# A change to a kernel

A Trainium2 kernel in Tile. Each change is traced through the code before it is run; then its result is given, and at the end why.

## The inputs

From the reference program:

~~~python
D_MODEL = 1024
BATCH = 1
SEQ = 256
DEPTH = 2
D_FF = 2816
EPS = 1e-6
Q_BLOCK = 128
NEG_INF = -1e30
MLA_HEADS = 8
MLA_NOPE_DIM = 64
MLA_ROPE_DIM = 32
MLA_V_DIM = 64
MLA_Q_RANK = 256
MLA_KV_RANK = 128
ROPE_BASE = 10000.0
DIFF_HEADS = 8
DIFF_HEAD_DIM = 32
POOL_WINDOWS = (2, 4, 8, 16)
POOL_GROUP = 128
POOL_WIDTH = POOL_GROUP * len(POOL_WINDOWS)
N_BRANCH = 3
BRANCH_WIDTH = 512
DIFF_QK = DIFF_HEADS * 2 * DIFF_HEAD_DIM
DIFF_V = DIFF_HEADS * 2 * DIFF_HEAD_DIM
GATE_WIDTH = N_BRANCH * D_MODEL
IN_SPLITS = (MLA_Q_RANK, MLA_KV_RANK, MLA_ROPE_DIM, DIFF_QK, DIFF_QK, DIFF_V, POOL_WIDTH, GATE_WIDTH)
IN_WIDTH = sum(IN_SPLITS)
HEAD_DIM = 64
D_PLE = 256
ATTN_Q_HEADS = 8
ATTN_KV_HEADS = 2
ATTN_GROUP = ATTN_Q_HEADS // ATTN_KV_HEADS
WINDOW = 128
ROPE_THETA = 500000.0
ROPE_DIM = HEAD_DIM // 4
MLSTM_HEADS = 4
MLSTM_CHUNK = 64
MLSTM_CONV = 4
GATE_CAP = 15.0
RWKV_HEADS = 4
RWKV_W_RANK = 64
RWKV_A_RANK = 64
RWKV_G_RANK = 128
RWKV_GN_EPS = 64e-5
def setup_inputs(seed=0):
    out = dict(first_inputs(seed))
    for name, value in second_inputs(seed + 1).items():
        if name != "x":
            out[name + "_2"] = value
    return out
def setup_inputs(seed=0):
    import zlib
    import numpy as np
    out = dict(_drawn_inputs(seed))
    spreads = {}
    factors = {'ffn1_norm': 2.886,
     'mla_q_norm': 8.0,
     'mla_kv_norm': 7.595,
     'diff_subln': 3.265,
     'pool_b': 3.71,
     'ffn2_norm': 3.968,
     'attn_sinks_2': 4.088,
     'mlstm_i_bias_2': 64.0,
     'rwkv_k_k_2': 34.408,
     'rwkv_ln_b_2': 8.0,
     'ln_ffn2_post_2': 3.016,
     'ln_ple_pre_2': 4.111}
    for name, (base, spread) in spreads.items():
        noise = np.random.default_rng([zlib.crc32(name.encode()), seed]).standard_normal(out[name].shape)
        drawn = base * np.exp(spread * noise) if base else spread * noise
        out[name] = __import__('jax').numpy.asarray(drawn.astype(out[name].dtype))
    for name, factor in factors.items():
        out[name] = (out[name] * factor).astype(out[name].dtype)
    return out
~~~

## The kernel

This version passes the check below. Parts that the changes do not touch are left out, as marked.

~~~python
import math
from contextlib import ExitStack, contextmanager
import numpy as np
import concourse.bass as bass
from concourse import mybir
F32 = mybir.dt.float32
F32R = mybir.dt.float32r
I32 = mybir.dt.int32
BF16 = mybir.dt.bfloat16
BF16_NP = mybir.dt.np(BF16)
AF = mybir.ActivationFunctionType
ALU = mybir.AluOpType
AX = mybir.AxisListType
PSUM = bass.MemoryType.PSUM
P = 128
T = 256
# ... lines 17 to 23 left out
EPS = 1e-6
# ... lines 25 to 31 left out
def _kchunks(w, nk):
    K, N = w.shape
    a = w.reshape(K // (P * nk), nk, P, N).transpose(0, 2, 1, 3)
    return np.ascontiguousarray(a).reshape(K // (P * nk), P, nk * N)
def _vec_names():
# ... lines 37 to 41 left out
    for l in range(DEPTH):
        out += [(f"b_{n}_{l}", 8) for n in ("f1i", "f1o", "mxi", "mxo", "f2i", "f2o", "pli", "plo", "mu")]
        out += [(f"b_{n}_{l}", 2) for n in ("w0", "a0", "kk", "ka", "rk", "lnw", "lnb", "mn")]
        out += [(f"b_cv_{l}", 16), (f"b_ib_{l}", 1), (f"b_fb_{l}", 1)]
    return out
def _const_names():
    return [("ident", 128), ("ones", 128), ("rot", 128),
            ("rot2", 128), ("icnt", 64), ("m4", 4), ("m2", 2), ("invf1", 1),
            ("invf2", 1)]
def _mask_names():
    return [("cz", 256), ("sw", 256), ("lz", 256), ("bd", 128), ("mk4", 512), ("mx1", 128), ("ms", 640), ("rst", 256)]
# ... lines 53 to 58 left out
def layout(inp):
# ... lines 60 to 111 left out
    for l in range(DEPTH):
        for n, k in (("f1i", "ln_ffn1_pre"), ("f1o", "ln_ffn1_post"), ("mxi", "ln_mix_pre"), ("mxo", "ln_mix_post"),
# ... lines 114 to 116 left out
            v[f"b_{n}_{l}"] = _cols(b[k][l])
# ... lines 118 to 133 left out
    d["vec"] = np.ascontiguousarray(np.concatenate([v[n] for n, _ in _vec_names()], axis=1))
# ... lines 135 to 154 left out
    m["mk4"] = np.concatenate([up * bd, inc * bd, up * bd, inc * bd], axis=1)
    m["mx1"] = ((p[:, None] + 1 == p[None, :]) & (p[:, None] % 2 == 0)).astype(np.float32)
    ms = []
    for z in (2, 4, 8, 16, 32):
        r, q = p[:, None] // z, p[None, :] // z
        ms.append(((r == q + 1) & (q % 2 == 0)).astype(np.float32))
# ... lines 161 to 171 left out
    c["m4"] = (p[:, None] // 32 == np.arange(4)[None]).astype(np.float32)
    c["m2"] = (p[:, None] // 64 == np.arange(2)[None]).astype(np.float32)
# ... lines 174 to 176 left out
    d["cst"] = np.ascontiguousarray(
        np.concatenate([np.asarray(c[n], np.float32) for n, _ in _const_names()], axis=1))
    d["msk"] = np.ascontiguousarray(
        np.concatenate([np.asarray(m[n]) for n, _ in _mask_names()], axis=1).astype(BF16_NP))
    return d
def two(b):
    return b.rearrange("p (a t) -> p a t", a=2)
def four(b):
    return b.rearrange("p (a t) -> p a t", a=4)
def bc(x, n):
    return x.unsqueeze(1).to_broadcast([x.shape[0], n, x.shape[1]])
class Net:
# ... lines 189 to 213 left out
    def phase(s, name, sb, ps):
        s.n += 1
        with s.tc.tile_pool(name=f"{name}_{s.n}", bufs=1, reuse_waits="tile") as a, \
# ... lines 217 to 221 left out
    def tile(s, shape, tag, dt=F32):
        s.n += 1
        pool, bufs = s.tags[tag]
        return pool.tile(shape, dt, tag=tag, name=f"{tag}_{s.n}", bufs=bufs)
    def t2(s, tag, dt=F32):
        return s.tile([P, 2, T], tag, dt)
    def ps(s, tag):
        return s.tile([P, 512], tag)
# ... lines 230 to 232 left out
    def c(s, name, lo=0, hi=None):
        o, w = s.coff[name]
        return s.cst[:, o + lo:o + (w if hi is None else hi)]
    def m(s, name, lo=0, hi=None):
        o, w = s.moff[name]
        return s.msk[:, o + lo:o + (w if hi is None else hi)]
    def fetch(s, out, ap):
        s.tc.keep_in_program_order(s.nc.sync.dma_start(out=out, in_=ap))
    def weights(s, aps, n=CH, parts=4, tags=("wh", "wl")):
# ... lines 242 to 244 left out
        for i in range(np_):
            for ap, n in zip(aps, ns):
                m = n // np_
                raws.append(s.tile([P, 1024], "raw"))
                s.fetch(raws[-1][:, :m], ap[:, i * m:(i + 1) * m])
        out = [Weight(n // parts) for n in ns]
        for i in range(parts):
            for j, w in enumerate(out):
# ... lines 253 to 256 left out
                w.parts.append((hi, lo))
# ... lines 258 to 276 left out
        s.nc.tensor.matmul(bank, lhsT=hi, rhs=a.rearrange("p a t -> p (a t)"), start=start, stop=False, skip_group_check=True)
        s.nc.tensor.matmul(bank[:, :T], lhsT=lo, rhs=a[:, 0], start=False, stop=stop, skip_group_check=True)
    def join(s, out, banks):
        for i, b in enumerate(banks):
            t = s.tile([P, T], "jn")
            s.nc.scalar.activation(t, b[:, T:], AF.Copy)
            s.nc.vector.tensor_tensor(out[:, i], b[:, :T], t, op=ALU.add)
    def gemm2(s, aps, act, tags, ws=None):
        ws = ws or s.weights(aps)
        bs = [[s.ps(t) for t in tags[2 * i:2 * i + 2]] for i in range(len(ws))]
        def tile(k, w, b):
            for j in range(2):
                s.mm2(b[j], w, k * T + j * P, act[k], k == 0, k == 7)
        if len(ws) > 1:
            for k in range(6):
                for w, b in zip(ws, bs):
                    tile(k, w, b)
            for w, b in zip(ws, bs):
                tile(6, w, b)
                tile(7, w, b)
        else:
            for j in range(2):
                for k in range(8):
                    s.mm2(bs[0][j], ws[0], k * T + j * P, act[k], k == 0, k == 7)
        return bs
# ... lines 302 to 306 left out
    def gemm(s, aps, act, tags=("mm", "mm", "mm"), width=256, ws=None, mid=None):
        ws = ws or s.weights(aps, 8 * width)
        bs = [s.ps(t) for _, t in zip(ws, tags)]
        def tile(k, w, b):
            width = w.m * len(w.parts) // 8
            for j in range(-(-width // P)):
                m = min(P, width - j * P)
                s.mm3(b[:m, j * T:(j + 1) * T], w, k * width + j * P, m, act[k], k == 0 and j == 0, k == 7)
        for k in range(6):
            for w, b in zip(ws, bs):
# ... lines 317 to 319 left out
        for w, b in zip(ws, bs):
            tile(6, w, b)
            tile(7, w, b)
        return bs
# ... lines 324 to 347 left out
    def warm(s, tag, n):
        b = s.ps(tag)
        for _ in range(n):
            s.chain(s.nc.tensor.matmul(b[:, :T].rearrange("p (a t) -> p a t", a=2), lhsT=s.zero, rhs=bc(s.zero, 2), start=True, stop=True))
    def spread(s, r, scale=1.0, tag="rb"):
        o = s.tile([P, T], tag)
        s.nc.scalar.activation(o, s.spread_ps(r), AF.Copy, scale=scale)
        return o
    def split(s, hi, lo, src, gain=None, pin=lambda i: i):
        nc = s.nc
        if gain is None:
            pin(nc.scalar.activation(hi, src, AF.Copy))
            pin(nc.vector.tensor_tensor(lo, src, hi.bitcast(F32), op=ALU.subtract))
        else:
            pin(nc.scalar.activation(hi, src, AF.Copy if isinstance(gain, float) else AF.Identity, scale=gain))
# ... lines 363 to 383 left out
        a.s, a.tag, a.per, a.ts = s, tag, per, {}
# ... lines 385 to 400 left out
    def tile(n, k, pin=lambda i: i):
        if n.gain:
            a = n.act[k]
            n.s.split(a[:, 0], a[:, 1], n.s.x[:, k], n.s.v(n.gain, k), pin)
# ... lines 405 to 421 left out
class Final(Norm):
# ... lines 423 to 425 left out
        n.both = s.tile([P, 8], "both")
        s.nc.vector.tensor_tensor(n.both, s.v(fin, 0, 8), s.v(gain, 0, 8), op=ALU.mult)
    def tile(n, k, pin=lambda i: i):
        a = n.act[k]
        n.s.split(a[:, 0], a[:, 1], n.s.x[:, k], n.both[:, k:k + 1], pin)
    def squares(n, b):
# ... lines 432 to 434 left out
        for i in range(2):
            s.nc.scalar.activation(sq[:, i], s.x[:, 2 * b + i], AF.Square, scale=s.v(n.fin, 2 * b + i))
# ... lines 437 to 456 left out
class Post:
# ... lines 458 to 469 left out
    def scale(p, o, bank):
# ... lines 471 to 473 left out
        s.chain(s.nc.scalar.activation(p.yg[o // 2][:, o % 2], bank[:, o % 2], AF.Copy, scale=s.v(p.gain, o)))
    def step(p, o, bank, late=False):
        s = p.s
        nc = s.nc
        if o in (6, 7):
            p.sq[o] = s.tile([P, T], "csum")
            s.chain(nc.scalar.activation(p.sq[o], bank[:, o % 2], AF.Square))
            p.held.append((o, bank))
# ... lines 482 to 485 left out
        if not late and (o < 2 or o in (6, 7)):
            for x in p.held:
                p.scale(*x)
# ... lines 489 to 501 left out
    def finish(p, eps, half, nxt, out=None):
# ... lines 503 to 519 left out
        def mul(k, n):
            y = p.yg[k // 2][:, k % 2:k % 2 + n]
            s.chain(nc.vector.tensor_tensor(y, y, bc(rb, n), op=ALU.mult))
# ... lines 523 to 542 left out
def ffn(s, nrm, wg, wu, wd, evac, ws=None, ahead=None, pre=None, mid=None):
# ... lines 544 to 547 left out
    def down(j, h, last):
        w, = s.weights([wd[j]], tags=("dh", "dl") if last else ("wh", "wl"))
        if last:
            ready.append(ahead and ahead())
        if not acc:
            acc.extend(s.ps("acc") for _ in range(4))
        order = [(kk, o) for o in Post.ORDER for kk in range(2)] if last else [(kk, o) for kk in range(2) for o in range(8)]
        for kk, o in order:
# ... lines 556 to 558 left out
            if last and kk == 1:
                evac(o, two(acc[o // 2]))
# ... lines 561 to 567 left out
    for j in range(NG):
# ... lines 569 to 582 left out
        nc.vector.tensor_tensor(ga, ga, bc(rb, 2), op=ALU.mult)
# ... lines 584 to 600 left out
def ffn_a(s, nrm, l, f, nxt, ws=None, ahead=None, pre=None, mid=None):
    nc, A = s.nc, s.A
    with s.phase("fa", dict(t=2, **FFN_SB), FFN_PS):
        rh = []
        def evac(o, bank):
            if o % 2 == 0:
                return
            if not rh:
                rh.append(s.spread(nrm.r, 0.5))
            t = s.t2("t")
            nc.vector.tensor_tensor(t, bank, bc(rh[0], 2), op=ALU.mult)
# ... lines 612 to 619 left out
    pi_ = s.tile([P, T], "row", I32)
    nc.scalar.dma_start(out=pi_, in_=pos_ap.to_broadcast([P, T]))
    ang, k, r = s.tile([P, T], "row"), s.tile([P, T], "row"), s.tile([P, T], "row")
# ... lines 623 to 641 left out
def distances(s, pos_ap):
    nc = s.nc
    pk, pq = s.tile([P, T], "row", I32), s.tile([P, 2], "posq", I32)
    nc.scalar.dma_start(out=pk, in_=pos_ap.to_broadcast([P, T]))
    nc.scalar.dma_start(out=pq, in_=pos_ap.rearrange("o (h p) -> (o p) h", p=P))
    hk, lk = s.tile([P, T], "row"), s.tile([P, T], "row")
    hq, lq = s.tile([P, 2], "v2"), s.tile([P, 2], "r2")
    for src, hi, lo in ((pk, hk, lk), (pq, hq, lq)):
        sh = s.tile([P, T], "row", I32)[:, :src.shape[1]]
# ... lines 651 to 654 left out
    dm = s.tile([P, 384], "dist")
    for h, o in ((1, slice(0, 256)), (0, slice(256, 384))):
        ks = slice(0, 256) if h else slice(0, 128)
        t = s.tile([P, T], "row")[:, ks]
# ... lines 659 to 661 left out
        nc.vector.scalar_tensor_tensor(dm[:, o], s.m("cz", 0 if h else P, 256), -1e3, t, op0=ALU.mult, op1=ALU.add)
    return dm
SMX = dict(mx=3, sm=3, rs=3)
def softmax_rows(s, sc):
    nc = s.nc
    mx, sm, rs = s.tile([P, 2], "mx"), s.tile([P, 2], "sm"), s.tile([P, 2], "rs")
    nc.vector.tensor_reduce(mx, sc, axis=AX.X, op=ALU.max, negate=True)
    for i in range(2):
        nc.scalar.activation(sc[:, i], sc[:, i], AF.Exp, bias=mx[:, i:i + 1], accum_out=sm[:, i:i + 1])
    nc.vector.reciprocal(rs, sm)
    return rs
def transposed(s, blocks):
# ... lines 674 to 678 left out
    nc.scalar.activation(t, b[:, :len(blocks) * P], AF.Copy)
# ... lines 680 to 685 left out
def mix_a(s, nrm, l, nxt, ws, ahead):
    with s.phase("ma", dict(th=6, y=2, qk=4, cc=4, sc=3, pT=2, qm=2, lam=3, o8=2, **SMX),
                 dict(S=2, PT=2, O=1)):
        return _mix_a(s, nrm, l, nxt, ws, ahead)
def _mix_a(s, nrm, l, nxt, ws, ahead):
# ... lines 691 to 693 left out
    bq, bk, bp = s.gemm(None, act, ("mm", "mm", "S"), ws=ws)
    rb = s.spread(nrm.r)
    r2 = bc(rb, 2)
    cq = s.t2("sc")
    nc.vector.tensor_tensor(cq, two(bq), r2, op=ALU.mult)
    ckv, kr = s.tile([P, T], "row"), s.tile([32, T], "row")
# ... lines 700 to 704 left out
    cka = s.t2("qm", F32R)
    s.split(cka[:, 0], cka[:, 1], ckv, s.v(f"a_kvn_{l}"))
    sq = s.t2("sc")
    nc.scalar.activation(sq, cq, AF.Square)
    sq1 = s.tile([P, T], "row")
    nc.vector.tensor_tensor(sq1, sq[:, 0], sq[:, 1], op=ALU.add)
    rq, _ = s.rstd(s.colsum(sq1), 2, 256 / 96, 96 * EPS)
    sq2 = s.tile([P, T], "row")
    nc.scalar.activation(sq2, ckv, AF.Square)
    rk, _ = s.rstd(s.colsum(sq2), 2, P)
    rkb = s.spread(rk)
    pin = s.tile([P, 4, T], "th")
    for j in range(2):
        b = s.gemm([A["a_win"][l, 7]], act)[0] if j else bp
        nc.vector.tensor_tensor(pin[:, 2 * j:2 * j + 2], two(b), r2, op=ALU.mult)
# ... lines 720 to 722 left out
    for c in range(3):
        b = s.ps("S")
# ... lines 725 to 728 left out
        if c < 2:
            for j in range(2):
                for e in range(2):
                    nc.scalar.activation(qT[4 * c + 2 * j + e][:64], b[e * 64:e * 64 + 64, j * T:(j + 1) * T], AF.Copy)
        else:
            qr = s.t2("sc")
            nc.scalar.activation(qr, two(b), AF.Copy)
            br = s.ps("PT")
            nc.tensor.matmul(br, lhsT=s.c("rot"), rhs=qr.rearrange("p a t -> p (a t)"), start=True, stop=True)
            qs = s.t2("sc")
            nc.vector.tensor_tensor(qs, two(br), bc(sin, 2), op=ALU.mult)
            nc.vector.tensor_tensor(qr, qr, bc(cos, 2), op=ALU.mult)
            nc.vector.tensor_tensor(qr, qr, qs, op=ALU.add)
            for h in range(8):
                nc.scalar.activation(qT[h][64:96], qr[32 * (h % 4):32 * (h % 4) + 32, h // 4], AF.Copy)
    bkr = s.ps("PT")
    nc.tensor.matmul(bkr[:32, :T], lhsT=s.c("rot")[:32, :32], rhs=kr, start=True, stop=True)
    ks = s.tile([32, T], "row")
# ... lines 747 to 749 left out
    for t in (kT.quad(0), kT.quad(1)):
        nc.scalar.activation(t[64:96], bc(kr, 4), AF.Copy)
    wkv, = s.weights([A["a_wukv"][l]], 1024, 2)
    for c in range(2):
        b = s.ps("S")
# ... lines 755 to 762 left out
    for h in range(2):
        b = s.ps("S")
        s.mm3t(b, wkv, 512, 512, cka, h, True, True)
        nc.scalar.activation(vm[:, h], b, AF.Copy, scale=rk[:, h:h + 1])
# ... lines 767 to 769 left out
    pq = Act(s, 4, "th", 2)
    cur = pin
    for st in range(4):
        sh = 1 << st
        dst = aa[st % 2]
        nc.vector.tensor_tensor(dst[:, st:, sh:], cur[:, st:, sh:], cur[:, st:, :T - sh], op=ALU.add)
        nc.vector.tensor_copy(dst[:, st:, :sh], cur[:, st:, :sh])
        m = s.tile([P, T], "row")
        nc.vector.scalar_tensor_tensor(m[:, 16:], dst[:, st, 16:], 0.5 / sh, pin[:, st, 16:], op0=ALU.mult, op1=ALU.subtract)
        nc.vector.tensor_tensor(m[:, :16], dst[:, st, :16], s.c("icnt", 16 * st, 16 * st + 16), op=ALU.mult)
        nc.vector.tensor_tensor(m[:, :16], m[:, :16], pin[:, st, :16], op=ALU.subtract)
        s.split(pq[st][:, 0], pq[st][:, 1], m)
        cur = dst
    for c in range(2):
        b = s.ps("S")
        for j in range(2):
            g = 2 * c + j
            s.mm3(b[:, j * T:(j + 1) * T], wp, g * P, P, pq[g], j == 0, True)
        for j in range(2):
            g = 2 * c + j
            y = s.tile([P, T], "row")
            nc.vector.tensor_scalar(y, b[:, j * T:(j + 1) * T], s.v(f"a_pb_{l}", g), s.v(f"a_ps_{l}", g),
                                    op0=ALU.add, op1=ALU.mult)
            s.split(yp[g][:, 0], yp[g][:, 1], y)
    dqk = Wide(s, 8, "cc")
    vd = []
    def proj(j):
        if j < 4:
            b, = s.gemm([A["a_win"][l, j]], act)
            nc.vector.scalar_tensor_tensor(dqk.pair(j), two(b), 32 ** -0.5 if j < 2 else 1.0, r2, op0=ALU.mult, op1=ALU.mult)
        else:
            if not vd:
                vd.append(s.tile([P, 2, 512], "cc"))
            b = s.gemm_t(A["a_win"][l, j], act)
            for h in range(2):
                nc.scalar.activation(vd[0][:, h, (j - 4) * T:(j - 3) * T], b[:, h * T:(h + 1) * T], AF.Copy,
                                     scale=nrm.r[:, h:h + 1])
    th = Wide(s, 24, "th")
    def gate(i):
        b, = s.gemm([A["a_win"][l, 8 + i]], act)
        g = th.pair(i)
        nc.vector.tensor_tensor(g, two(b), r2, op=ALU.mult)
        nc.scalar.activation(g, g, AF.Tanh, scale=0.5)
    def mla(qt):
        nk = P * (qt + 1)
        ob = s.ps("O")
        for pr in range(4):
            b = s.ps("S")
            for e in range(2):
                nc.tensor.matmul(b[:, e * nk:(e + 1) * nk], lhsT=qT[2 * pr + e][:96, qt * P:(qt + 1) * P],
                                 rhs=kT[2 * pr + e][:96, :nk], start=True, stop=True)
            sc = s.tile([P, 2, nk], "sc")
            nc.vector.scalar_tensor_tensor(sc, two(b[:, :2 * nk]), rq[:, qt:qt + 1], bc(s.m("cz", 0 if qt else P, 256), 2),
                                           op0=ALU.mult, op1=ALU.add)
            rs = softmax_rows(s, sc)
            for e in range(2):
                nc.vector.tensor_scalar(sc[:, e], sc[:, e], rs[:, e:e + 1], None, op0=ALU.mult)
            pt = transposed(s, [sc[:, e, j * P:(j + 1) * P] for e in range(2) for j in range(qt + 1)])
            for e in range(2):
                hd = 2 * pr + e
                for j in range(qt + 1):
                    i = e * (qt + 1) + j
                    nc.tensor.matmul(ob[e * 64:e * 64 + 64, pr * P:(pr + 1) * P], lhsT=vm[:, j, hd * 64:hd * 64 + 64],
                                     rhs=pt[:, i * P:(i + 1) * P], start=j == 0, stop=j == qt, skip_group_check=True)
            if pr == 3:
                ts = slice(qt * P, (qt + 1) * P)
                hi, lo = ym.halves(0, 4)
                s.split(hi[:, :, ts], lo[:, :, ts], four(ob))
            yield
    lv = s.v(f"a_lam_{l}", 0, 4)
    lp, le, nlam = (s.tile([P, 2], "lam") for _ in range(3))
    nc.vector.tensor_tensor(lp[:32], lv[:32, 0:2], lv[:32, 2:4], op=ALU.mult)
    lb = s.ps("st")
    nc.tensor.matmul(lb[:, :2], lhsT=s.c("ones")[:32], rhs=lp[:32], start=True, stop=True)
    nc.scalar.activation(le, lb[:, :2], AF.Exp)
    nc.vector.tensor_tensor(nlam[:, 0:1], le[:, 1:2], le[:, 0:1], op=ALU.subtract)
    nc.vector.tensor_scalar(nlam[:, 0:1], nlam[:, 0:1], lam0, None, op0=ALU.subtract)
    nc.vector.tensor_scalar(nlam[:, 1:2], s.v(f"a_sub_{l}"), 1.0 - lam0, None, op0=ALU.mult)
    def diff(qt):
        nk = P * (qt + 1)
# ... lines 850 to 866 stand in the diff
                nc.vector.scalar_tensor_tensor(sc[:, 0], sc[:, 0], rs[:, 0:1], sc[:, 1], op0=ALU.mult, op1=ALU.add)
                pt = transposed(s, [sc[:, 0, i * P:(i + 1) * P] for i in range(qt + 1)])
                for i in range(qt + 1):
                    nc.tensor.matmul(ob[:, hd * 64:hd * 64 + 64], lhsT=pt[:, i * P:(i + 1) * P],
                                     rhs=vd[0][:, i, hd * 64:hd * 64 + 64], start=i == 0, stop=i == qt, skip_group_check=True)
                if hd == 7:
                    o3 = ob.rearrange("p (a d) -> p a d", a=8)
                    o = s.tile([P, 8, 64], "qm")
                    nc.scalar.activation(o, o3, AF.Square)
                    ss = s.tile([P, 8], "o8")
                    nc.vector.tensor_reduce(ss, o, axis=AX.X, op=ALU.add)
                    r, _ = s.rstd(ss, 8, 64, tv="o8", tr="o8")
                    nc.vector.tensor_tensor(o, o3, r.unsqueeze(2).to_broadcast([P, 8, 64]), op=ALU.mult)
                    tb = s.ps("PT")
                    of = o.rearrange("p a d -> p (a d)")
                    for i in range(4):
                        nc.tensor.transpose(tb[:, i * P:(i + 1) * P], of[:, i * P:(i + 1) * P], s.c("ident"))
                    ts = slice(qt * P, (qt + 1) * P)
                    for i in range(2):
                        hi, lo = yd.pair(i)
                        s.split(hi[:, :, ts], lo[:, :, ts], four(tb)[:, 2 * i:2 * i + 2], nlam[:, 1:2])
                yield
    def items():
        yield from mla(1)
        yield from mla(0)
        yield from diff(1)
        yield from diff(0)
    it = items()
    for j in range(6):
        proj(j)
        next(it)
    for i in range(12):
        gate(i)
        for _ in range(2 if i < 6 else 1):
            next(it, None)
    for _ in it:
        pass
    ma = Act(s, 8)
    mg = Wide(s, 8, "qk")
    for n, y in ((2, yp), (0, ym), (1, yd)):
        for hf in range(2):
            w, = s.weights([A["a_wbr"][l, hf * 3 + n]])
            bs = [s.ps("S" if hf else "mm"), s.ps("S" if hf else "mm")]
            for k in range(4):
                for o in range(4):
                    s.mm3(bs[o // 2][:, (o % 2) * T:(o % 2 + 1) * T], w, k * 512 + o * P, P,
                          y[k], k == 0 and o % 2 == 0, k == 3)
            for i in range(2):
                g, m = th.pair(4 * n + 2 * hf + i), mg.pair(2 * hf + i)
                if n == 2:
                    nc.vector.scalar_tensor_tensor(m, g, 1.0, two(bs[i]), op0=ALU.add, op1=ALU.mult)
                else:
                    t = s.t2("sc")
                    nc.vector.scalar_tensor_tensor(t, g, 1.0, two(bs[i]), op0=ALU.add, op1=ALU.mult)
                    nc.vector.tensor_tensor(m, m, t, op=ALU.add)
                if n == 1:
                    s.split(*ma.pair(2 * hf + i), m, 0.5)
    def add(b, ps):
        xs = s.x[:, 2 * b:2 * b + 2]
        nc.vector.tensor_tensor(xs, xs, two(ps), op=ALU.add)
        nxt.step(b)
    b0, b1 = s.gemm([A["a_wout"][l, 0], A["a_wout"][l, 1]], ma)
    add(0, b0)
    add(1, b1)
    ws = [s.weights([A["a_wout"][l, j]]) for j in (2, 3)]
    ready = ahead()
    for j in (2, 3):
        b, = s.gemm(None, ma, ("S",), ws=ws[j - 2])
        add(j, b)
    nxt.finish()
    return ready
def rwkv(s, nrm, l, rb, first, wrk, yh, yl):
    nc, A = s.nc, s.A
    act, r2 = nrm.act, bc(rb, 2)
    U = Wide(s, 8, "ra")
    def shift(j, b):
        u, d = s.t2("ud"), s.t2("ud")
        nc.vector.tensor_tensor(u, two(b), r2, op=ALU.mult)
        nc.vector.tensor_tensor(d[:, :, 1:], u[:, :, :T - 1], u[:, :, 1:], op=ALU.subtract)
        nc.vector.tensor_scalar(d[:, :, 0:1], u[:, :, 0:1], -1.0, None, op0=ALU.mult)
        for i in range(2):
            nc.vector.scalar_tensor_tensor(U[2 * j + i], d[:, i], s.v(f"b_mu_{l}", 2 * j + i), u[:, i], op0=ALU.mult, op1=ALU.add)
    half, omk, gam = s.tile([P, 4], "half"), s.tile([P, 2], "omk"), s.tile([P, 2, 4], "gam")
    nc.vector.tensor_scalar(half[:, 0:2], s.v(f"b_w0_{l}", 0, 2), 0.5, None, op0=ALU.mult)
    nc.vector.tensor_scalar(half[:, 2:4], s.v(f"b_a0_{l}", 0, 2), 0.5, None, op0=ALU.mult)
    nc.vector.tensor_scalar(omk, s.v(f"b_ka_{l}", 0, 2), -1.0, 1.0, op0=ALU.mult, op1=ALU.add)
    b3, b1, b0 = first
    shift(3, b3)
    tw, sg = s.tile([P, T], "row"), s.tile([P, T], "sg")
    nc.scalar.activation(tw[:64], U[6][:64], AF.Tanh)
    nc.scalar.activation(tw[64:], U[6][64:], AF.Copy)
    nc.scalar.activation(sg, U[7], AF.Tanh, scale=0.5)
    nc.vector.tensor_scalar(sg, sg, 1.0, None, op0=ALU.add)
    yield
    bw, ba = s.ps("rw"), s.ps("rw")
    for b, o in ((bw, 0), (ba, 256)):
        for j in range(2):
            nc.tensor.matmul(b[:, j * T:(j + 1) * T], lhsT=wrk[:, o + j * P:o + (j + 1) * P], rhs=tw, start=True, stop=True)
    lw, a = s.t2("el"), s.t2("el")
    for j in range(2):
        nc.scalar.activation(lw[:, j], bw[:, j * T:(j + 1) * T], AF.Tanh, bias=half[:, j:j + 1], scale=0.5)
        nc.scalar.activation(a[:, j], ba[:, j * T:(j + 1) * T], AF.Tanh, bias=half[:, 2 + j:3 + j], scale=0.5)
    cdec = -0.5 * math.exp(-0.5)
    nc.vector.tensor_scalar(lw, lw, 1.0, cdec, op0=ALU.add, op1=ALU.mult)
    nc.vector.tensor_scalar(a, a, 1.0, 0.5, op0=ALU.add, op1=ALU.mult)
    LE = s.tile([P, 2, 2, T], "ra")
    L, E = LE[:, 0], LE[:, 1]
    for j in range(2):
        nc.vector.tensor_tensor_scan(L[:, j], s.m("rst"), lw[:, j], 0.0, op0=ALU.mult, op1=ALU.add)
    nc.scalar.activation(E, L, AF.Exp)
    Ei, Ep = s.t2("el"), s.t2("el")
    nc.scalar.activation(Ei, L, AF.Exp, scale=-1.0)
    ep4, l4, e4 = (x.rearrange("p a (c t) -> p a c t", c=4) for x in (Ep, L, E))
    nc.vector.memset(ep4[:, :, :, 0:1], 1.0)
    for j in range(2):
        nc.scalar.activation(ep4[:, j, :, 1:], l4[:, j, :, :63], AF.Exp)
    nc.vector.tensor_copy(gam.unsqueeze(3), e4[:, :, :, 63:64])
    yield
    shift(1, b1)
    b2, = s.gemm([A["b_win_r"][l, 2]], act)
    k3 = U.pair(1)
    sq, kk = s.t2("el"), s.t2("el")
    for j in range(2):
        kc = s.v(f"b_kk_{l}", j)
        nc.scalar.activation(sq[:, j], U[2 + j], AF.Square, scale=kc)
        nc.vector.tensor_scalar(kk[:, j], U[2 + j], kc, None, op0=ALU.mult)
    bs = s.ps("st")
    for h in range(2):
        for j in range(2):
            nc.tensor.matmul(bs[:, (2 * h + j) * 2:(2 * h + j) * 2 + 2], lhsT=sq[:, j, h * P:(h + 1) * P], rhs=s.c("m2"),
                             start=True, stop=True)
    v8, rn = s.tile([P, 8], "t8"), s.tile([P, 8], "t8")
    nc.vector.tensor_scalar(v8, bs[:, :8], 1e-24, None, op0=ALU.max)
    nc.gpsimd.tensor_tensor(rn, v8, s.mhalf[:, :8], op=ALU.pow)
    yield
    bn = s.ps("rw")
    rx = s.tile([P, 8, 64], "ud")
    nc.vector.tensor_copy(rx, rn.unsqueeze(2).to_broadcast([P, 8, 64]))
    rxf = rx.rearrange("p a d -> p (a d)")
    for j in range(2):
        for h in range(2):
            q = (2 * h + j) * 2
            nc.tensor.matmul(bn[:, j * T + h * P:j * T + (h + 1) * P],
                             lhsT=rxf[:, q * 64:(q + 2) * 64], rhs=s.c("ident"), start=True, stop=True)
    k2 = s.t2("el")
    for j in range(2):
        nc.vector.tensor_scalar(k2[:, j], a[:, j], s.v(f"b_ka_{l}", j), omk[:, j:j + 1], op0=ALU.mult, op1=ALU.add)
    nc.vector.tensor_tensor(k2, k2, k3, op=ALU.mult)
    nc.vector.tensor_tensor(kk, kk, two(bn), op=ALU.mult)
    AR, BK = s.tile([P, 4, 2, P], "rp"), s.tile([P, 2, 2, T], "ra")
    v4 = lambda x: x.rearrange("p a (h t) -> p (a h) t", h=2)
    nc.vector.scalar_tensor_tensor(AR[:, :, 0], v4(kk), -1.0, v4(Ep), op0=ALU.mult, op1=ALU.mult)
# ... lines 1019 to 1027 stand in the diff
    yield
    bon = s.tile([P, 2, 2, T], "rp")
    for j in range(2):
        nc.vector.scalar_tensor_tensor(bon[:, 0, j], U[j], s.v(f"b_rk_{l}", j), k2[:, j], op0=ALU.mult, op1=ALU.mult)
    bb = s.ps("rw")
    bdf = s.tile([P, P], "bdf")
    nc.vector.tensor_copy(bdf, s.m("bd"))
    nc.tensor.matmul(bb, lhsT=bdf, rhs=bon[:, 0].rearrange("p a t -> p (a t)"), start=True, stop=True)
    nc.vector.tensor_tensor(bon[:, 0], two(bb), U.pair(2), op=ALU.mult)
    bg = s.ps("rw")
    for j in range(2):
        nc.tensor.matmul(bg[:, j * T:(j + 1) * T], lhsT=wrk[:, 512 + j * P:512 + (j + 1) * P], rhs=sg, start=True, stop=True)
    nc.scalar.activation(bon[:, 1], two(bg), AF.Copy, scale=0.5)
    for j in range(2):
        nc.scalar.activation(bon[:, 0, j], bon[:, 0, j], AF.Identity, bias=s.v(f"b_lnb_{l}", j))
    yield
    def tok(dst, f):
        b = s.ps("rw")
        for h in range(2):
            for j in range(2):
                nc.tensor.transpose(b[:, (2 * h + j) * P:(2 * h + j + 1) * P], f(j, h), s.c("ident"))
        nc.scalar.activation(dst, two(b), AF.Copy)
    tA, tV = s.tile([P, 2, 2, T], "rp"), s.tile([P, 2, 2, T], "rp")
    Bt, Kt, At, Vt = tA[:, 0], tA[:, 1], tV[:, 0], tV[:, 1]
    hs = lambda h: slice(h * P, (h + 1) * P)
# ... lines 1053 to 1067 stand in the diff
    tok(Kt, lambda j, h: BK[:, 1, j, hs(h)])
    tok(Bt, lambda j, h: BK[:, 0, j, hs(h)])
    X, T_, Z = (s.tile([P, 8, P], "ra") for _ in range(3))
    for h in range(2):
        for i in range(2):
            o = slice(4 * h + 2 * i, 4 * h + 2 * i + 2)
            nc.vector.tensor_tensor(X[:, o], un[2 * h + i][:, :, T:T + P], bc(s.m("mx1"), 2), op=ALU.mult)
        o = slice(4 * h, 4 * h + 4)
        nc.vector.tensor_tensor(X[:, o], X[:, o], nb4(s.c("ident")), op=ALU.add)
        b = s.ps("rw")
        for i in range(4):
            nc.tensor.transpose(b[:, i * P:(i + 1) * P], X[:, 4 * h + i], s.c("ident"))
        nc.scalar.activation(T_[:, o], four(b), AF.Copy)
    yield
    tok(At, lambda j, h: AR[:, 2 * j + h, 0])
    tok(Vt, lambda j, h: U[4 + j][:, hs(h)])
    for st in range(5):
        for h in range(2):
            o = slice(4 * h, 4 * h + 4)
            b = s.ps("rw")
            for i in range(4):
                u = 4 * h + i
                nc.tensor.matmul(b[:, i * P:(i + 1) * P], lhsT=unit(u, 2), rhs=T_[:, u], start=True, stop=True)
            nc.vector.tensor_tensor(Z[:, o], four(b), nb4(s.m("ms", st * P, (st + 1) * P)), op=ALU.mult)
        yield
        for h in range(2):
            o = slice(4 * h, 4 * h + 4)
            if st < 4:
                b = s.ps("rw")
                for i in range(4):
                    u = 4 * h + i
                    nc.tensor.matmul(b[:, i * P:(i + 1) * P], lhsT=X[:, u], rhs=Z[:, u], start=True, stop=True)
                nc.vector.tensor_tensor(T_[:, o], T_[:, o], four(b), op=ALU.add)
            b = s.ps("rw")
            for i in range(4):
                u = 4 * h + i
                nc.tensor.matmul(b[:, i * P:(i + 1) * P], lhsT=Z[:, u], rhs=X[:, u], start=True, stop=True)
            nc.vector.tensor_tensor(X[:, o], X[:, o], four(b), op=ALU.add)
        yield
    MV = s.t2("el")
    b = s.ps("rw")
    for u in range(8):
        h, c = u // 4, u % 4
        nc.tensor.matmul(b[:, u * 64:u * 64 + 64], lhsT=unit(u, 0), rhs=Vt[:, h, c * 64:c * 64 + 64], start=True, stop=True)
    nc.scalar.activation(MV, two(b), AF.Copy)
    TA = s.tile([P, 4, P], "el")
    b = s.ps("rw")
    for u in range(8):
        h, j, e, c = u // 4, (u % 4) // 2, u % 2, u % 4
        nc.tensor.matmul(b[e * 64:e * 64 + 64, (2 * h + j) * P:(2 * h + j + 1) * P], lhsT=At[:, h, c * 64:c * 64 + 64],
                         rhs=X[:, u], start=True, stop=True, skip_group_check=True)
    nc.scalar.activation(TA, four(b), AF.Copy)
    yield
    ub, yb = s.ps("rw"), s.ps("rw")
    for b, lf, rf in ((ub, lambda u: X[:, u], MV), (yb, lambda u: unit(u, 1), Vt)):
        for u in range(8):
            h, c = u // 4, u % 4
            nc.tensor.matmul(b[:, u * 64:u * 64 + 64], lhsT=lf(u), rhs=rf[:, h, c * 64:c * 64 + 64],
                             start=u == 0, stop=False, skip_group_check=True)
    def norm(h):
        y4 = yb.rearrange("p (a d) -> p a d", a=8)[:, 4 * h:4 * h + 4]
        b4 = lambda x: x.unsqueeze(2).to_broadcast([P, 4, 64])
        mu, ss = s.tile([P, 4], "t8"), s.tile([P, 4], "t8")
        nc.vector.tensor_reduce(mu, y4, axis=AX.X, op=ALU.add)
        nc.vector.tensor_scalar(mu, mu, 1.0 / 64, None, op0=ALU.mult)
        yc, sq = s.tile([P, 4, 64], "el"), s.tile([P, 4, 64], "el")
        nc.vector.tensor_tensor(yc, y4, b4(mu), op=ALU.subtract)
        nc.scalar.activation(sq, yc, AF.Square)
        nc.vector.tensor_reduce(ss, sq, axis=AX.X, op=ALU.add)
        rg, _ = s.rstd(ss, 4, 64, 64e-5, "t8", "t8")
        nc.vector.tensor_tensor(yc, yc, b4(rg), op=ALU.mult)
        yield
        ycf = yc.rearrange("p a d -> p (a d)")
        b = s.ps("rw")
        for j in range(2):
            nc.tensor.transpose(b[:, j * P:(j + 1) * P], ycf[:, j * P:(j + 1) * P], s.c("ident"))
        o = s.tile([P, 2, P], "el")
        for j in range(2):
            nc.vector.scalar_tensor_tensor(o[:, j], b[:, j * P:(j + 1) * P], s.v(f"b_lnw_{l}", j), bon[:, 0, j, hs(h)],
                                           op0=ALU.mult, op1=ALU.add)
        nc.vector.tensor_tensor(o, o, bon[:, 1, :, hs(h)], op=ALU.mult)
        s.split(yh[:, :, hs(h)], yl[:, :, hs(h)], o)
    Us = s.t2("el")
    S = None
    s.mark = {}
    for c in range(4):
        h, rs = c // 2, slice((c % 2) * 64, (c % 2) * 64 + 64)
        if S is not None:
            for j in range(2):
                o = slice(h * T + j * P, h * T + (j + 1) * P)
                ins = nc.tensor.matmul(ub[rs, o], lhsT=TA[:, 2 * h + j, rs], rhs=S[:, j], start=False, stop=True, skip_group_check=True)
            s.mark[f"ub{c}"] = ins.ins
        nc.scalar.activation(Us[rs, h], ub[rs, h * T:(h + 1) * T], AF.Copy)
        if S is not None:
            for j in range(2):
                o = slice(h * T + j * P, h * T + (j + 1) * P)
                nc.tensor.matmul(yb[rs, o], lhsT=AR[:, 2 * j + h, 1, rs], rhs=S[:, j], start=False, stop=False, skip_group_check=True)
        if c < 3:
            sb = s.ps("st")
            for j in range(2):
                o = slice(j * P, (j + 1) * P)
                nc.tensor.matmul(sb[:, o], lhsT=Kt[rs, h, o], rhs=Vt[rs, h, o], start=j == 0, stop=False, skip_group_check=True)
            for j in range(2):
                o = slice(j * P, (j + 1) * P)
# ... lines 1172 to 1174 left out
            for j in range(2):
                g = gam[:, j, c:c + 1]
                nc.vector.scalar_tensor_tensor(S1[:, j], sb[:, j * P:(j + 1) * P], g, s.m("bd"), op0=ALU.mult, op1=ALU.mult)
                if S is not None:
                    nc.vector.scalar_tensor_tensor(S1[:, j], S[:, j], g, S1[:, j], op0=ALU.mult, op1=ALU.add)
            S = S1
# ... lines 1181 to 1186 left out
        if c == 2:
            for _ in norm(0):
# ... lines 1189 to 1194 left out
def mlstm(s, nrm, l, rb, wif, yh, yl):
    nc, A = s.nc, s.A
    act, r2 = nrm.act, bc(rb, 2)
    b, = s.gemm(None, act, ws=wif)
    gi, gf, one = (s.tile([4, T], "row") for _ in range(3))
# ... lines 1200 to 1204 left out
    nc.scalar.activation(gi, gi, AF.Tanh, bias=bi[:4, 0:1], scale=1.0 / 15)
    nc.scalar.activation(gf, gf, AF.Tanh, bias=bi[:4, 1:2], scale=1.0 / 15)
    nc.scalar.activation(gf, gf, AF.Exp, scale=-15.0)
    nc.scalar.activation(gf, gf, AF.Ln, bias=1.0)
    nc.vector.memset(one, 1.0)
    G, M = s.tile([4, T], "row"), s.tile([4, T], "row")
    nc.vector.tensor_tensor_scan(G, one, gf, 0.0, op0=ALU.mult, op1=ALU.subtract)
    nc.vector.scalar_tensor_tensor(gi, gi, 15.0, G, op0=ALU.mult, op1=ALU.subtract)
    nc.vector.tensor_tensor_scan(M, one, gi, NEG, op0=ALU.mult, op1=ALU.max)
# ... lines 1214 to 1221 left out
    nc.scalar.activation(cm[:, 0:8], bt[:, 0:8], AF.Copy)
    nc.scalar.activation(cm[:, 8:16], bt[:, 8:16], AF.Exp)
    qk = s.tile([P, 4, T], "att")
    for c in range(2):
        b, = s.gemm([A["b_win_m"][l, c]], act)
        x, t = s.t2("sc"), s.t2("sc")
        nc.vector.tensor_tensor(x, two(b), r2, op=ALU.mult)
        for i in range(2):
            cv = lambda j: s.v(f"b_cv_{l}", 4 * j + 2 * c + i)
            o = qk[:, 2 * c + i]
            nc.scalar.activation(o, x[:, i], AF.Copy, scale=cv(3))
# ... lines 1233 to 1236 left out
        nc.scalar.activation(t, o, AF.Tanh, scale=0.5)
        nc.vector.scalar_tensor_tensor(o, t, 1.0, o, op0=ALU.add, op1=ALU.mult)
        yield
    qm = s.tile([P, 2, 2, T], "att")
    for e in range(2):
        nc.scalar.activation(qm[:, e], qk[:, 0:2], AF.Copy, scale=s.c("m2", e, e + 1))
# ... lines 1243 to 1245 left out
    for h in range(2):
        nc.scalar.activation(va[:, h, :, 0:64], b[:, h * T:(h + 1) * T].rearrange("p (a d) -> p a d", a=4), AF.Copy,
                             scale=nrm.r[:, h:h + 1])
# ... lines 1249 to 1251 left out
    nc.vector.tensor_tensor(so, two(bo), r2, op=ALU.mult)
    nc.scalar.activation(so, so, AF.Tanh, scale=0.5)
# ... lines 1254 to 1256 left out
    for hd in range(4):
        j, e = hd // 2, hd % 2
        bm = s.ps("PT")
        nc.tensor.matmul(bm[:, :T], lhsT=s.c("ident")[:4, hd:hd + 1].to_broadcast([4, P]), rhs=M[:4], start=True, stop=True)
        wm = s.tile([P, 384], "sc")
        nc.vector.scalar_tensor_tensor(wm[:, :T], s.m("lz"), NEG, bm[:, :T], op0=ALU.mult, op1=ALU.add)
        nc.vector.scalar_tensor_tensor(wm[:, T:], s.m("lz", 0, P), NEG, bm[:, P:T], op0=ALU.mult, op1=ALU.add)
        nc.scalar.activation(wm[:, :T], wm[:, :T], AF.Exp, bias=cm[:, hd:hd + 1])
        nc.scalar.activation(wm[:, T:], wm[:, T:], AF.Exp, bias=cm[:, 4 + hd:5 + hd])
        b = s.ps("S")
        nc.tensor.matmul(b[:, :T], lhsT=qk[:, 2 + j, :P], rhs=qm[:, e, j], start=True, stop=True)
        nc.tensor.matmul(b[:, T:T + P], lhsT=qk[:, 2 + j, P:], rhs=qm[:, e, j, P:], start=True, stop=True)
# ... lines 1269 to 1271 left out
        o0, o1 = (slice((2 * h + e) * 65, (2 * h + e) * 65 + 65) for h in range(2))
        nc.tensor.matmul(nb[:, o0], lhsT=wm[:, 0:P], rhs=va[:, 0, hd], start=True, stop=True, skip_group_check=True)
        nc.tensor.matmul(nb[:, o1], lhsT=wm[:, P:T], rhs=va[:, 0, hd], start=True, stop=False, skip_group_check=True)
        nc.tensor.matmul(nb[:, o1], lhsT=wm[:, T:], rhs=va[:, 1, hd], start=False, stop=True, skip_group_check=True)
        if e == 1:
            nc.scalar.activation(nu[:, :, 2 * j:2 * j + 2], nb[:, :260].rearrange("p (h a d) -> p h a d", h=2, a=2), AF.Copy)
# ... lines 1278 to 1281 left out
    q8 = s.tile([P, 8, 64], "sc")
# ... lines 1283 to 1290 left out
    rr, _ = s.rstd(ss, 8, 64, EPS, "t8", "t8")
    nc.vector.tensor_tensor(rr, rr, de, op=ALU.mult)
    h8 = s.tile([P, 8, 64], "sc")
# ... lines 1294 to 1300 left out
    nc.vector.scalar_tensor_tensor(so, so, 1.0, two(b), op0=ALU.add, op1=ALU.mult)
# ... lines 1302 to 1306 left out
def swa(s, nrm, l, rb, yh, yl):
    nc, A = s.nc, s.A
    act, r2 = nrm.act, bc(rb, 2)
# ... lines 1310 to 1312 left out
    def rope(x, n):
        b = s.ps("PT")
        nc.tensor.matmul(b[:, :n * T], lhsT=s.c("rot2"), rhs=x.rearrange("p a t -> p (a t)"), start=True, stop=True)
        t = s.tile([P, n, T], "sc")
        nc.vector.tensor_tensor(t, b[:, :n * T].rearrange("p (a t) -> p a t", a=n), bc(sin, n), op=ALU.mult)
        nc.vector.tensor_tensor(x, x, bc(cos, n), op=ALU.mult)
        nc.vector.tensor_tensor(x, x, t, op=ALU.add)
    b, = s.gemm([A["b_win_akv"][l]], act)
    kv = s.t2("sc")
    nc.vector.tensor_tensor(kv, two(b), r2, op=ALU.mult)
    bv = s.ps("S")
# ... lines 1324 to 1326 left out
    nc.scalar.activation(vt, bv[:, :T].rearrange("p (a t) -> p a t", a=2), AF.Copy)
    rope(kv[:, 0:1], 1)
    km = s.t2("km")
    for e in range(2):
        nc.vector.tensor_scalar(km[:, e], kv[:, 0], s.c("m2", e, e + 1), None, op0=ALU.mult)
    yield
    q = s.tile([P, 4, T], "att")
    for c in range(2):
        b, = s.gemm([A["b_win_aq"][l, c]], act)
        nc.vector.scalar_tensor_tensor(q[:, 2 * c:2 * c + 2], two(b), 0.125, r2, op0=ALU.mult, op1=ALU.mult)
        rope(q[:, 2 * c:2 * c + 2], 2)
        yield
    for qt in (1, 0):
        nk = P * (qt + 1)
        ob = s.ps("O")
        for i in range(4):
            b = s.ps("S")
            for e in range(2):
                nc.tensor.matmul(b[:, e * nk:(e + 1) * nk], lhsT=q[:, i, qt * P:(qt + 1) * P], rhs=km[:, e, :nk],
                                 start=True, stop=True)
            sc = s.tile([P, 2, nk], "sc")
            nc.vector.scalar_tensor_tensor(sc, bc(s.m("sw", 0 if qt else P, 256), 2), NEG, two(b[:, :2 * nk]),
                                           op0=ALU.mult, op1=ALU.add)
            mx, sm, es, rs = (s.tile([P, 2], "t8") for _ in range(4))
            sk2 = sk[:, 2 * i:2 * i + 2]
            nc.vector.tensor_reduce(mx, sc, axis=AX.X, op=ALU.max)
# ... lines 1353 to 1355 left out
            for e in range(2):
                nc.scalar.activation(sc[:, e], sc[:, e], AF.Exp, bias=mx[:, e:e + 1], accum_out=sm[:, e:e + 1])
# ... lines 1358 to 1360 left out
            for e in range(2):
                nc.vector.tensor_scalar(sc[:, e], sc[:, e], rs[:, e:e + 1], None, op0=ALU.mult)
            pt = transposed(s, [sc[:, e, j * P:(j + 1) * P] for e in range(2) for j in range(qt + 1)])
            for e in range(2):
                for j in range(qt + 1):
                    n = e * (qt + 1) + j
                    nc.tensor.matmul(ob[e * 64:e * 64 + 64, i * P:(i + 1) * P], lhsT=vt[:, j, e * 64:e * 64 + 64],
                                     rhs=pt[:, n * P:(n + 1) * P], start=j == 0, stop=j == qt, skip_group_check=True)
            if i == 3:
                ts = slice(qt * P, (qt + 1) * P)
# ... lines 1371 to 1374 left out
def mix_b(s, nrm, l, nxt, ws, ahead):
    nc, A = s.nc, s.A
    with s.phase("mb", dict(ra=7, rp=4, el=6, ud=2, sg=1, half=1, omk=1, gam=1, S_=2, bdf=1, t8=12), dict(rw=2)):
        wrk = s.tile([P, 768], "ra")
        s.fetch(wrk, A["b_wrk"][l])
        wif = s.weights([A["b_win_if"][l]], 512, 1, ("el", "el"))
        first = s.gemm(None, nrm.act, ("mm", "mm", "rw"), ws=ws)
        rb = s.spread(nrm.r)
        y = Act(s, 8)
        rw = rwkv(s, nrm, l, rb, first, wrk, *y.pair(3))
        next(rw)
        with s.phase("mb1", dict(att=2, va=1, cm=1, so=1, nu=1, sink=1, km=1, vt=1, sc=3, pT=1), dict(S=1, PT=1, O=1)):
# ... lines 1387 to 1400 left out
            for _ in items():
                next(rw, None)
# ... lines 1403 to 1405 left out
            for _ in rw:
                pass
            tiles(2, w2, range(4))
        with s.phase("mb2", dict(yg=4), dict(accB=2, up=1)):
# ... lines 1410 to 1417 left out
            for o in Post.ORDER:
# ... lines 1419 to 1421 left out
                post.step(o, two(acc[o // 2]))
# ... lines 1423 to 1434 left out
def block_b(s, n, ws, out):
# ... lines 1436 to 1438 left out
    for l in range(DEPTH):
# ... lines 1440 to 1445 left out
        with s.phase("pl", dict(pj=2), {}):
            pj = Wide(s, 8, "pj")
            def proj():
                for b in range(4):
# ... lines 1450 to 1454 left out
                    nc.scalar.activation(pj.pair(b), two(ps), AF.Copy)
            def early():
                pt = s.t2("ga")
                s.fetch(pt, A["pT"][l])
                pa.append(s.tile([P, 2, 2, T], "pt", F32R))
# ... lines 1460 to 1466 left out
            with s.phase("pg", dict(yg=4, pg=2), dict(pgb=4, up=1)):
                post = Post(s, f"b_plo_{l}")
                def gate(k, n, ps):
                    g = s.t2("pg")[:, :n]
                    nc.vector.tensor_tensor(g, ps, bc(rb, n), op=ALU.mult)
                    nc.scalar.activation(g, g, AF.Tanh, scale=0.5)
# ... lines 1473 to 1479 left out
                bs = s.gemm(None, m.act, ("mm", "mm", "pgb"), ws=ws, mid=lambda: rb.append(s.spread(m.r)))
                rb = rb[0]
                w3 = s.weights([A["b_wpg"][l, 3]])
                for j in range(3):
                    gate(2 * j, 2, two(bs[j]))
                ws = None if last else ahead_ffn(s, "b", 1, l + 1)()
                for j in range(2):
# ... lines 1487 to 1489 left out
                    gate(6 + j, 1, two(b)[:, 0:1])
                for o in range(8):
                    post.scale(o, pj.pair(o // 2))
# ... lines 1493 to 1531 left out
~~~

## The check

Each version is built for the chip and then run in the instruction-level simulator with its race detector on. The run must end, and the outputs must be finite and agree with the reference within bounds. A version can fail by a data race, a semaphore race, a deadlock, NaN or inf, wrong values, a read of memory that it has not written, or a refusal by the build. The simulator fills memory that was never written with NaN and refuses most reads of bytes that still belong to an earlier tile. Tile gives a tile its slot at its first write; tiles of one tag take their slots in the order in which the code first writes them, while other ready work may be reordered; a deadlock over slots is found when the kernel is built. The race detector takes semaphore waits and drains, with what follows from them, as order. Queue order serves between TensorE's matmuls and transposes, except in the row-tile case below; on another engine it does not order a compute instruction's write after an earlier compute instruction's read, whatever the distance. It also counts as data races, when nothing orders them, two engines on one PSUM bank and 32-partition quadrant, reads included; two matmuls from different row tiles of one tiling mode into one bank and quadrant; and two Pool instructions in which different Q7 cores both read or both write the same 16 partitions, the cores being counted from each operand's start partition. A wait on an engine's compute instruction covers its earlier compute instructions. Most reads of SBUF or PSUM bytes last written under another tensor's name are refused, padding included.

## Change 1, to the kernel above

~~~diff
--- before.py
+++ after.py
@@ -850,17 +850,18 @@
         ob = s.ps("O")
         dm = s.dist[:, 0:256] if qt else s.dist[:, 256:384]
         for j in range(4):
-            qm = s.tile([P, 4, P], "qm")
-            for i in range(4):
-                nc.vector.tensor_scalar(qm[:, i], dqk[j][:, qt * P:(qt + 1) * P], s.c("m4", i, i + 1), None, op0=ALU.mult)
+            bm = [s.ps("S"), s.ps("S")]
+            for e in range(2):
+                for m in range(2):
+                    g = slice((2 * e + m) * 32, (2 * e + m) * 32 + 32)
+                    nc.tensor.matmul(bm[m][:, e * nk:(e + 1) * nk], lhsT=dqk[j][g, qt * P:(qt + 1) * P], rhs=dqk[4 + j][g, :nk],
+                                     start=True, stop=True)
             for e in range(2):
                 hd = 2 * j + e
-                b = s.ps("S")
+                sc = s.tile([P, 2, nk], "sc")
                 for m in range(2):
-                    nc.tensor.matmul(b[:, m * nk:(m + 1) * nk], lhsT=qm[:, 2 * e + m], rhs=dqk[4 + j][:, :nk],
-                                     start=True, stop=True)
-                sc = s.tile([P, 2, nk], "sc")
-                nc.vector.scalar_tensor_tensor(sc, bc(dm, 2), -(2.0 ** -(hd + 1)), two(b[:, :2 * nk]), op0=ALU.mult, op1=ALU.add)
+                    nc.vector.scalar_tensor_tensor(sc[:, m], dm, -(2.0 ** -(hd + 1)), bm[m][:, e * nk:(e + 1) * nk],
+                                                   op0=ALU.mult, op1=ALU.add)
                 rs = softmax_rows(s, sc)
                 nc.vector.tensor_tensor(rs[:, 1:2], rs[:, 1:2], nlam[:, 0:1], op=ALU.mult)
                 nc.vector.tensor_scalar(sc[:, 1], sc[:, 1], rs[:, 1:2], None, op0=ALU.mult)
@@ -1019,9 +1020,6 @@
     nc.vector.tensor_tensor(kk, kk, a, op=ALU.mult)
     nc.vector.tensor_tensor(BK[:, 0], kk, Ei, op=ALU.mult)
     nc.vector.tensor_tensor(BK[:, 1], k2, Ei, op=ALU.mult)
-    BKm = [s.tile([P, 2, 2, T], "ra") for _ in range(2)]
-    nc.vector.tensor_scalar(BKm[0], BK, s.c("m2", 0, 1), None, op0=ALU.mult)
-    nc.scalar.activation(BKm[1], BK, AF.Copy, scale=s.c("m2", 1, 2))
     shift(0, b0)
     nc.vector.tensor_tensor(AR[:, :, 1], v4(U.pair(0)), v4(E), op=ALU.mult)
     shift(2, b2)
@@ -1053,15 +1051,15 @@
     un = []
     for h in range(2):
         for j in range(2):
+            bs = [s.ps("rw"), s.ps("rw")]
+            for i in range(2):
+                for e in range(2):
+                    g = slice(e * 64, e * 64 + 64)
+                    nc.tensor.matmul(bs[e][:, i * T:(i + 1) * T], lhsT=BK[g, 1 - i, j, hs(h)],
+                                     rhs=AR[g, 2 * j + h].rearrange("p a t -> p (a t)"), start=True, stop=True)
+            un.append(s.tile([P, 2, 512], "ra"))
             for e in range(2):
-                u = 4 * h + 2 * j + e
-                b = s.ps("rw")
-                rhs = AR[:, 2 * j + h].rearrange("p a t -> p (a t)")
-                nc.tensor.matmul(b[:, 0:T], lhsT=BKm[e][:, 1, j, hs(h)], rhs=rhs, start=True, stop=True)
-                nc.tensor.matmul(b[:, T:], lhsT=BKm[e][:, 0, j, hs(h)], rhs=rhs, start=True, stop=True)
-                if u % 2 == 0:
-                    un.append(s.tile([P, 2, 512], "ra"))
-                nc.vector.tensor_tensor(un[u // 2][:, u % 2], b, s.m("mk4"), op=ALU.mult)
+                nc.vector.tensor_tensor(un[-1][:, e], bs[e], s.m("mk4"), op=ALU.mult)
             yield
     unit = lambda u, i: un[u // 2][:, u % 2, i * P:(i + 1) * P]
     nb4 = lambda x: bc(x, 4)
~~~

### Trace

1. The diff, hunk by hunk.
- Hunk 1 (`diff` in `_mix_a`): removes the masked copy `qm` (tag "qm", four `tensor_scalar` with `m4`). Takes two PSUM tiles `bm` of tag "S" per `j`. Four matmuls now read 32-partition slices `g` of `dqk[j]` and `dqk[4 + j]` and write `bm[m][:, e * nk:(e + 1) * nk]`. One `scalar_tensor_tensor` per `m` fills `sc[:, m]`.
- Hunk 2 (`rwkv`): removes the two `BKm` tiles (tag "ra") with their VectorE and ScalarE masking by `m2`.
- Hunk 3 (`rwkv`): takes two PSUM tiles `bs` of tag "rw" per `(h, j)`. Four matmuls read 64-partition slices of `BK` and `AR` and write `bs[e][:, i * T:(i + 1) * T]`. One `un` tile (tag "ra") per `(h, j)`.

2. Hunk 1, values. Is the sliced product the masked product? `c["m4"]` column `i` is 1 where `p // 32 == i`, so `qm[:, 2 * e + m]` kept partitions `(2e+m)*32` to `+32` and zeroed the rest. Contracting over `g = slice((2 * e + m) * 32, (2 * e + m) * 32 + 32)` gives the same sum. The old `sc[:, m]` came from `b[:, m * nk:(m + 1) * nk]` of head `e`; the new one comes from `bm[m][:, e * nk:(e + 1) * nk]`, the same pair `(e, m)`. `dm` is 256 wide for `qt = 1` (`nk = 256`) and 128 wide for `qt = 0` (`nk = 128`), matching `sc[:, m]`. The largest column is 512, one bank. The arithmetic is unchanged.

3. Hunk 1, operands. `lhsT` and `rhs` use the same `g`, so both start at partition 0, 32, 64 or 96, and the output starts at PSUM partition 0. The Trainium skill, "TensorE: Matmul & The Clock Gate", gives 0/32/64/96 as the tile positions and takes the row from the operands' start partition. These operands are legal and put the four matmuls in four different row tiles. The new `scalar_tensor_tensor` has one SBUF tensor input (`dm`), one PSUM input and an immediate, which is allowed. `dqk` is written in `proj(0)` to `proj(3)`; `diff(1)` is reached after the 8 yields of `mla`, by which time `proj(5)` has run.

4. Hunk 1, the loop for `qt = 1`, `j = 0`, in issue order:
- `e=0, m=0`: rows 0-31, writes `bm[0][:, 0:256]`
- `e=0, m=1`: rows 32-63, writes `bm[1][:, 0:256]`
- `e=1, m=0`: rows 64-95, writes `bm[0][:, 256:512]`
- `e=1, m=1`: rows 96-127, writes `bm[1][:, 256:512]`

`lhsT` has 128 columns (`qt * P:(qt + 1) * P`), so every output covers all 128 partitions, all four quadrants. For `j = 2` the pattern is the same on `dqk[2]`, `dqk[6]`. The last trip, `qt = 0`, `j = 3`, writes columns 0:128 and 128:256 of the same two banks.

5. Do two row tiles meet in one bank? `bm[0]` is written from rows 0-31 and then from rows 64-95; `bm[1]` from rows 32-63 and then from rows 96-127. All four have K = 32, one tiling mode. The banks are indexed by `m`, and the row tile by `2 * e + m`, so each bank gets two row tiles. The Trainium skill, "PSUM — Partial Sum Buffer", states that different row tiles cannot access one bank at the same time, that software has to synchronise them, and that disjoint columns do not help. What orders the first and third matmul? The loop issues all four before any evacuation, so no reader of `bm[0]` stands between them. The inputs of the third matmul were written long before, so any wait it carries is on VectorE and not on the first matmul. The matmul into `bm[1]` between them is another queued TensorE instruction, not a wait. Tile gives two TensorE instructions on one tile queue order only, and the check does not accept queue order across row tiles. Nothing printed closes this: it is a bank conflict on `bm[0]`, and again on `bm[1]`.

6. Hunk 1, slots. "ma" has `S=2`. At `j = 0` both slots go to `bm`; `bm[0]` and `bm[1]` are last read in the `e = 1` trip, after one `yield`. What runs during that yield? `diff(1)` begins at the ninth item, inside the `gate` loop (six items in the `proj` loop, two after `gate(0)`). `gate` calls `s.gemm` with default tags, so it takes "mm". The last `mla` tile of tag "S" is read before `diff` starts. The `e = 1` evacuation needs an "sc" slot of 3, and the earlier `sc` tiles free through `transposed` on "PT" and "pT". At `j = 1` the new `bm` wait for reads that depend on none of them. There is no cycle.

7. Hunk 1, flags and removed waits. Every matmul has `start=True, stop=True`; a second start clears the bank's bits but leaves the data of the other columns, and nothing accumulates. With `qm` gone, the matmuls depend directly on the VectorE write in `proj`, which Tile tracks through the `dqk` tiles. Tag "qm" has fewer users.

8. Hunks 2 and 3, values. `m2` column `e` selects `p // 64 == e`, the slice `g`. `i = 0` takes `BK[g, 1, j, hs(h)]` into columns 0:256, and `i = 1` takes `BK[g, 0, ...]` into 256:512, as the two old matmuls did. `un[-1]` at `(h, j)` is `un[2h + j]`, which equals `u // 2`, and `e` equals `u % 2`. For `h=1, j=0`: `un[2]`, units 4 and 5. `unit` reads the same places.

9. Hunk 3, row tiles. For `h=0, j=0`: rows 0-63 write `bs[0][:, 0:256]`, rows 64-127 write `bs[1][:, 0:256]`, then the same rows write columns 256:512 of the same banks. Here bank and row tile share the index `e`, so each bank sees one row tile. On the next trip the slot is reused only after the `tensor_tensor` into `un[-1][:, e]` has read it, and that read waited on the matmuls. This access is clean.

10. Hunk 3, slots. `rw=2`: both slots are taken and both are read before the `yield`. In "ra" (7 slots), `BK` now lives until the last `un` trip, but it already lived until `tok(Bt, ...)`. Two tiles fewer pass through the tag, so the four `un` find slots more easily. `AR[:, :, 0]`, `AR[:, :, 1]` and both halves of `BK` are written before this loop. The number of yields per `(h, j)` stays at one by the context line's indent.

11. Weighing. Values, slots and initialisation hold in all three hunks, and hunk 3 separates its row tiles by bank. Hunk 1 pairs rows 0-31 with 64-95 in `bm[0]` and rows 32-63 with 96-127 in `bm[1]`, unordered on every schedule. A build refusal of the partition-96 operand is possible but has no support in the printed lines. The forecast is a PSUM bank conflict reported as a data race, at the first `j` trip of `diff(1)` in layer 0.

Verdict before the run: it fails with a data race (chance of passing: 6 in 100).

### Result

The version failed with a data race.

~~~text
PsumBankConflict: PSUM bank conflict (core 0): PE WRITE(S_780_3705) and the earlier PE WRITE(S_780_3705) both use PSUM bank 4, partitions 0-31, and nothing orders them: the earlier instruction is PE instruction #1958 and engine PE is only synchronized with PE instructions through #1936. PSUM collision: two Tensor Engine matmuls from different row tiles (stationary operands at SBUF partitions 0 and 64, tiling mode 32x128) write the same PSUM bank quadrant (partitions 0-127 and 0-127) without ordering. The PE array runs different row tiles of one tiling mode concurrently; on trn2 this is NRT error 1004 (PSUM_COLLISION) at 4 or more fp32 columns per matmul and silently wrong sums at 1-2 columns.
Prior Instruction I-3707 :  PE Matmult out=[dt.float32@S_780_3705_set:[[512, 128], [1, 256]]] in=[dt.float32@cc_677_3206_set:[[1024, 32], [1, 256]], dt.float32@cc_639_3014_set+128:[[1024, 32], [1, 128]]] start_tensor_calc=True stop_tensor_calc=True tile_size=(32, 128) tile_position=(0, 0) 
Current Instruction I-3709 :  PE Matmult out=[dt.float32@S_780_3705_set+256:[[512, 128], [1, 256]]] in=[dt.float32@cc_677_3206_set+65536:[[1024, 32], [1, 256]], dt.float32@cc_639_3014_set+65664:[[1024, 32], [1, 128]]] start_tensor_calc=True stop_tensor_calc=True tile_size=(32, 128) tile_position=(64, 0)  update:S[PE_49]+=3
~~~

## Trying a fix

Step 5 found this. I-3707 (position 0, columns from 0) and I-3709 (position 64, columns from 256) are the two writes of `bm[0]`, here `S_780_3705`; `bm[1]` pairs 32 with 96. The repair needs one row tile per bank between evacuations, within `S=2`.

~~~diff
--- before.py
+++ after.py
@@ -851,15 +851,14 @@
         dm = s.dist[:, 0:256] if qt else s.dist[:, 256:384]
         for j in range(4):
-            bm = [s.ps("S"), s.ps("S")]
             for e in range(2):
+                hd = 2 * j + e
+                bm = [s.ps("S"), s.ps("S")]
                 for m in range(2):
                     g = slice((2 * e + m) * 32, (2 * e + m) * 32 + 32)
-                    nc.tensor.matmul(bm[m][:, e * nk:(e + 1) * nk], lhsT=dqk[j][g, qt * P:(qt + 1) * P], rhs=dqk[4 + j][g, :nk],
+                    nc.tensor.matmul(bm[m][:, :nk], lhsT=dqk[j][g, qt * P:(qt + 1) * P], rhs=dqk[4 + j][g, :nk],
                                      start=True, stop=True)
-            for e in range(2):
-                hd = 2 * j + e
                 sc = s.tile([P, 2, nk], "sc")
                 for m in range(2):
-                    nc.vector.scalar_tensor_tensor(sc[:, m], dm, -(2.0 ** -(hd + 1)), bm[m][:, e * nk:(e + 1) * nk],
+                    nc.vector.scalar_tensor_tensor(sc[:, m], dm, -(2.0 ** -(hd + 1)), bm[m][:, :nk],
                                                    op0=ALU.mult, op1=ALU.add)
                 rs = softmax_rows(s, sc)
~~~

Each "S" tile now receives one matmul from one row tile. A later tile in that slot waits for the `scalar_tensor_tensor` that read it, and that read waited for the earlier matmul, so row tiles are ordered through VectorE. At most two "S" tiles are live, and the reads need only an "sc" slot, so no cycle appears. What remains is a hidden fault in the 96-row position or in hunk 3, whose banks each keep one row tile. Chance of passing: 88 in 100.

The patched version passed the check.

The run confirms the repair in the simulator; the patched version was not run on a chip. It cures the fault: a read by VectorE now stands between row tiles that reuse a slot. It gives up issuing the four row tiles of one `j` together; two go at a time. The forecast's "Each "S" tile" holds only in `diff`: `mla` writes two matmuls per tile, both on rows 0-95. Hunks 2 and 3 passed with it, untested alone.

## Why change 1 failed

The rule that decides the case is in the message and in the Trainium skill, "PSUM — Partial Sum Buffer": matmuls from different row tiles of one tiling mode must not write one bank and quadrant unsynchronised. Before the change, the masked `qm` kept all 128 partitions in the contraction, so both matmuls into `b` used the full array height and queue order served. A chip would be harmed (not run): the skill page reports error 1004 from 4 fp32 columns upward, and these matmuls write 256.

The trace in hindsight. Step 5 decided it, on the loop run in step 4. The second conflict, in `bm[1]`, was not reached by the failing run, since the report stops at the first pair; the patched version removes it by the same move of `bm` into the `e` loop. The doubt in step 11 about partition 96 is settled for the build and the simulator: the build accepted the failing version, and the patched version keeps `g` and passed. Step 6 leaned on left-out lines of `transposed` for "PT" and "pT", and step 3 on the left-out `Wide`. "Layer 0" in step 11 is likely; the message does not name the layer.

To carry over. When a masked 128-partition matmul is replaced by matmuls on partition slices, list for each PSUM tile the start partitions of the operands that write it. Different row tiles of one tiling mode that write one bank and quadrant, with no read of the tile, other wait or explicit drain between the writes, are a bank conflict even at disjoint columns.
